# A change to a kernel

A Trainium2 kernel in raw Bass. Each change is traced through the code before it is run; then its result is given, and at the end why.

## The inputs

From the reference program:

~~~python
D_MODEL = 1024
BATCH = 1
SEQ = 1024
DEPTH = 2
GRID_W = 64
N_META = 16
EPS = 1e-6
ATTN_HEADS = 8
ATTN_KV_HEADS = 2
HEAD_DIM = 128
KV_REP = ATTN_HEADS // ATTN_KV_HEADS
ROPE_AXIS_DIM = HEAD_DIM // 2
ROPE_THETA = 10000.0
Q_BLOCK = 128
ATTN_WIDTH = ATTN_HEADS * HEAD_DIM
KV_WIDTH = ATTN_KV_HEADS * HEAD_DIM
S5_WIDTH = D_MODEL
S5_GROUP = 16
S5_GROUPS = S5_WIDTH // S5_GROUP
S5_STATE = 64
EVEN_IN_WIDTH = 2 * ATTN_WIDTH + 2 * KV_WIDTH + 2 * S5_WIDTH
EVEN_SPLITS = (ATTN_WIDTH, ATTN_WIDTH + KV_WIDTH, ATTN_WIDTH + 2 * KV_WIDTH,
               2 * ATTN_WIDTH + 2 * KV_WIDTH, 2 * ATTN_WIDTH + 2 * KV_WIDTH + S5_WIDTH)
MLSTM_WIDTH = 2 * D_MODEL
MLSTM_HEADS = 8
MLSTM_HEAD_V = MLSTM_WIDTH // MLSTM_HEADS
MLSTM_HEAD_QK = MLSTM_HEAD_V // 2
CONV_W = 5
CHUNK = 64
PAD_FRONT = CHUNK - N_META
NEG_BIG = -1e9
N_EVEN = (DEPTH + 1) // 2
N_ODD = DEPTH // 2
kernel_name = 'hybrid_attn_s5_mlstm_encoder'
~~~

The reference program's inputs, by name, type and shape:

~~~text
x: float32 [1, 1024, 1024]
meta_tokens: float32 [16, 1024]
norm_pre: float32 [2, 1024]
norm_post: float32 [2, 1024]
w_in_even: float32 [1, 1024, 4608]
q_norm: float32 [1, 128]
k_norm: float32 [1, 128]
ssm_a_re: float32 [1, 2, 64, 64]
ssm_a_im: float32 [1, 2, 64, 64]
ssm_log_dt: float32 [1, 2, 64]
ssm_b_re: float32 [1, 2, 64, 64, 16]
ssm_b_im: float32 [1, 2, 64, 64, 16]
ssm_c_re: float32 [1, 2, 64, 16, 64]
ssm_c_im: float32 [1, 2, 64, 16, 64]
ssm_d: float32 [1, 1024]
w_glu: float32 [1, 1024, 1024]
b_glu: float32 [1, 1024]
w_out_even: float32 [1, 2048, 1024]
w_in_odd: float32 [1, 1024, 4096]
conv_w: float32 [1, 5, 2048]
conv_b: float32 [1, 2048]
w_q: float32 [1, 8, 256, 128]
w_k: float32 [1, 8, 256, 128]
w_v: float32 [1, 8, 256, 256]
w_igate: float32 [1, 2, 2048, 8]
b_igate: float32 [1, 2, 8]
w_fgate: float32 [1, 2, 2048, 8]
b_fgate: float32 [1, 2, 8]
w_ogate: float32 [1, 2048, 2048]
b_ogate: float32 [1, 2048]
head_norm: float32 [1, 2048]
mlstm_skip: float32 [1, 2048]
w_out_odd: float32 [1, 2048, 1024]
~~~

## The kernel

This version passes the check below. Parts that the changes do not touch are left out, as marked.

~~~python
from contextlib import ExitStack, contextmanager
import math
import numpy as np
import concourse.bass as bass
from concourse import mybir
D = 1024
L = 1040
META = 16
P = 128
KC = D // P
HEADS, KV, HD = 8, 2, 128
G, GP, NS = 64, 16, 64
T = P // GP
CH = L // T
GB = 8
W2 = 2048
MH, MV, MK = 8, 256, 128
# ... lines 18 to 42 left out
    def __init__(self, sem, per=1, credit=0):
        self.sem, self.per, self.credit = sem, per, credit
    def start(self, eng):
        eng.sem_inc(self.sem, self.credit)
    def wait(self, eng, i, k):
        eng.wait_ge(self.sem, i * self.per + (k + self.credit))
class Steps:
    def __init__(self, eng, sem):
        self.eng, self.sem, self.n, self.base = eng, sem, 0, 0
# ... lines 52 to 62 left out
        before = self.n
# ... lines 64 to 68 left out
def trunk(nc, a, out):
    outer = ExitStack()
    Stage.finished = []
    with outer:
# ... lines 73 to 88 left out
        low = Stage(nc, below)
        room = low.sb("room", [P, 2 * D + KC * FIRST_COLS])
        given = dict(w=room[:, 0:2 * D].rearrange("p (b n) -> p b n", b=2),
                     x=[room[:, 2 * D + q * 2 * FIRST_COLS:2 * D + (q + 1) * 2 * FIRST_COLS].rearrange(
# ... lines 93 to 104 stand in the diff
            given["y"] = [keys[:, j // 2, j % 2, :] for j in range(4)]
            spare = t["C"][:, :, :, :].rearrange("p q g n -> p (q g n)")
            given["y"] += [spare[:, j * L:(j + 1) * L] for j in range(2)]
            vt = se.sb("v", [P, NT, KV, HD + 1])
# ... lines 109 to 121 stand in the diff
            units, count = odd_units()
# ... lines 123 to 142 stand in the diff
    def __init__(self, nc, stack):
        self.nc, self.stack, self.sems = nc, stack, []
    def sb(self, name, shape, dtype=F32):
        Stage.count += 1
        return self.stack.enter_context(self.nc.sbuf_tensor(f"{name}_{Stage.count}", shape, dtype))
# ... lines 148 to 150 left out
    def sem(self, name):
        Stage.count += 1
        self.sems.append(self.nc.alloc_semaphore(f"{name}_{Stage.count}"))
        return self.sems[-1]
    def flag(self, name, per=1, credit=0):
        return Signal(self.sem(name), per, credit)
@contextmanager
def stage(nc):
    with ExitStack() as stack:
# ... lines 160 to 166 stand in the diff
def rows_of(region):
# ... lines 168 to 209 left out
    def __init__(self, nc, s, units, raw, loaded, tiles=None):
        assert units % 2 == 0
        self.nc, self.units = nc, units
        self.tiles = tiles or (KC,) * units
        self.raw, self.loaded = raw, loaded
# ... lines 215 to 220 left out
        half = self.tiles[u] // 2
        for part in range(2):
# ... lines 223 to 239 left out
    def product(self, pe, i, u, region, x, first=True, last=True, between=None):
# ... lines 241 to 256 left out
ROWS = []
for _m in (112, 112, 128, 112, 112, 128, 112, 112, 112):
    ROWS.append((sum(n for _, n in ROWS), _m))
FIRST_COLS = 352
EARLY = 2
LAST_ROWS = [(META + i * P, P) for i in range((L - META) // P)]
def load_rows(sp, a, dst, off, m, sem):
    if off < META:
        sp.dma_start(dst[0:META - off, :], a["meta_tokens"][off:META, :]).then_inc(sem, 16)
        sp.dma_start(dst[META - off:m, :], a["x"][0:off + m - META, :]).then_inc(sem, 16)
# ... lines 267 to 273 stand in the diff
    groups = [tiles[g:g + SL] for g in range(0, NTL, SL)]
    NG = len(groups)
    W = max(sum(m for _, m in g) for g in groups)
    more = h is not None
    NORMS = 2 if more else 1
    with stage(nc) as s:
# ... lines 280 to 283 left out
        part = early = s.sb("part", [P, 2, D])
# ... lines 285 to 299 left out
        tile_loaded = [s.sem(f"tile_loaded{b}") for b in range(2)]
# ... lines 301 to 307 stand in the diff
        wv = w_out.rearrange("(k p) n -> k p n", p=P)
        cv = cat.rearrange("k p t -> p k t")
# ... lines 310 to 313 left out
        with nc.Block() as block:
            @block.sync
            def _(sp):
                def load_x(hf, g, q):
                    off, n = group_cols(g)
                    at = hf * NG + g
                    if at and q == 0:
                        sp.wait_ge(xl_done, HK * at)
                    sp.dma_start(xr[q][:, :, 0:n],
                                 cv[:, hf * HK + q * HQ:hf * HK + (q + 1) * HQ, off:off + n]).then_inc(xl[q], 16)
                def load_w(at):
# ... lines 325 to 330 stand in the diff
                    load_w(at)
# ... lines 332 to 338 left out
                load_w(HK)
                load_w(HK + 1)
                for j in range(NORMS):
# ... lines 342 to 347 stand in the diff
                for at in range(HK + 2, 2 * HK):
# ... lines 349 to 352 left out
                if then:
                    win = a["w_in_odd"].rearrange("(k p) n -> p k n", p=P)
                    for u in range(2):
                        then.load(sp, u, win[:, :, u * P:(u + 1) * P])
# ... lines 357 to 362 stand in the diff
                        if more:
                            sp.wait_ge(squared, 2 * t - 2)
                            sp.wait_ge(scaled, t - 1)
                        sp.wait_ge(stored[b], 16 * (t // 2))
                    sp.dma_start(early[0:m, b, :], d["part"][t, 0:m, :]).then_inc(tile_loaded[b], 16)
# ... lines 368 to 373 left out
                for t, (off, m) in enumerate(tiles):
                    sp.wait_ge(made, t + 1)
                    dst = d["res"][off:off + m, :] if more else out[off - META:off - META + m, :]
# ... lines 377 to 387 stand in the diff
                        nc.gpsimd.tensor_tensor(w[1][:, at % HK, cols], wr[:, at % 2, cols],
                                                w[0][:, at % HK, cols].bitcast(F32), ALU.subtract).then_inc(wl_done, 1)
                if then:
# ... lines 391 to 584 left out
    at = 2 * G * GP
# ... lines 586 to 602 left out
        for q, part in enumerate(("re", "im")):
# ... lines 604 to 611 left out
        for q, part in enumerate(("re", "im")):
# ... lines 613 to 616 left out
def complex_table(eng, do, out, tmp, pw, x, sign, groups=GB):
# ... lines 618 to 624 left out
    do(tt(out[:, 0], tmp[:, 0], tmp[:, 1], ALU.subtract))
# ... lines 626 to 632 stand in the diff
        tmp = s.sb("tmp", [P, 2, GB, T, GP])
        wl = s.sb("w_in", [P, GB, 2, P])
# ... lines 635 to 641 stand in the diff
        summed = s.flag("summed", per=GB, credit=GB)
        stored = s.flag("stored", per=GB, credit=GB)
        steps = s.sem("dve_steps")
        uv = d["u"].rearrange("s p g c -> (s p) g c")
        with nc.Block() as block:
            @block.sync
            def _(sp):
# ... lines 649 to 659 stand in the diff
                    sp.dma_start(us[:, g, :], uv[:, g, :]).then_inc(loaded[n % 2], 16)
            @block.vector
            def _(dve):
                do = Steps(dve, steps)
                do.free(nc.vector.memset(t["Z"][:, 0, :, :], 0.0))
                with do.loop((G // GB - EARLY) // 2, 12) as i:
                    for b in range(2):
                        n = i * 2 + b + EARLY
                        turned.wait(dve, n, -4)
# ... lines 669 to 674 left out
            def _(pe):
                turned.start(pe)
                summed.start(pe)
# ... lines 678 to 688 stand in the diff
                            last = nc.tensor.transpose(tp[m % 2][:, n * P:(n + 1) * P],
                                                       table[:, b, q, g].rearrange("p s q -> p (s q)"), c["ident"][:, :])
                        last.then_inc(turned.sem, 1)
                    copied.wait(pe, nb, 4)
                    pe.wait_ge(loaded[b], 16 * (nb // 2 + 1))
                    for g in range(GB):
                        stored.wait(pe, nb, g - 3)
# ... lines 696 to 703 left out
# ... lines 704 to 709 stand in the diff
                        for m in range(4):
                            turned.wait(act, nb, m + 1)
                            summed.wait(act, nb, 2 * m + 2 - GB)
                            nc.scalar.activation(wl[:, 2 * m:2 * m + 2, :, :].rearrange("p g q m -> p (g q m)"),
                                                 tp[m % 2][:, :], ACT.Copy).then_inc(copied.sem, 1)
                        for g in range(GB):
                            summed.wait(act, nb, g + 1)
# ... lines 717 to 721 left out
def s5_scan(nc, gp, t, tmp, steps, turns):
    do = Steps(gp, steps)
    tt = nc.gpsimd.tensor_tensor
    with do.loop(CH // 2, 6) as i:
        for b in range(2):
            now = t["Z"][:, bass.ds(i * 2 + b, 1), :, :]
            nxt = t["Z"][:, bass.ds(i * 2 + (b + 1), 1), :, :].rearrange("p k q g -> p (k q) g")
            gp.sem_inc(turns, 1)
# ... lines 730 to 732 left out
# ... lines 733 to 739 stand in the diff
    NB = G // GB
    with stage(nc) as s:
# ... lines 742 to 744 left out
        table = s.sb("tab", [P, 4, 2, GB, T, GP])
# ... lines 746 to 748 left out
        ys = vt[:, :, :, :].rearrange("p t n f -> p (t n f)")[:, 0:2 * GB * CH].rearrange("p (b g c) -> p b g c", b=2, g=GB)
        ends = [s.ps(f"lags{b}", 512) for b in range(2)]
        zero = [s.ps(f"lag_zero{b}", 512) for b in range(2)]
# ... lines 752 to 757 stand in the diff
        done, y_copied = s.sem("outputs_done"), s.sem("outputs_copied")
        y_stored = given["y_stored"]
# ... lines 760 to 763 left out
        with nc.Block() as block:
            @block.sync
            def _(sp):
# ... lines 767 to 778 left out
# ... lines 779 to 784 stand in the diff
# ... lines 785 to 790 left out
                def load_y(n):
                    sp.wait_ge(y_stored[n % 2], 16 * T * (n // 2 + 1))
# ... lines 793 to 814 left out
            def _(dve):
# ... lines 816 to 841 left out
                def gather(n):
                    if n >= 2:
                        dve.wait_ge(done, (n - 1) * GB)
                    for q in range(2):
# ... lines 846 to 851 stand in the diff
# ... lines 852 to 856 left out
            def _(pe):
                flat = "p t q -> p (t q)"
                def lags(n):
                    for m in range(GB):
# ... lines 861 to 867 stand in the diff
# ... lines 868 to 899 left out
# ... lines 900 to 905 stand in the diff
# ... lines 906 to 933 left out
    def __init__(self, nc, s, tiles, buffers=2):
        self.nc, self.tiles, self.buffers = nc, tiles, buffers
        self.raw = s.sb("w_raw", [P, 2, KC, P])
# ... lines 937 to 941 left out
        half = self.tiles[u] // 2
        for part in range(2):
# ... lines 944 to 948 left out
        half = self.tiles[u] // 2
# ... lines 950 to 952 left out
        tiles, b = slice(part * half, (part + 1) * half), u % self.buffers
        hi, lo, raw = self.hi[:, b, tiles], self.lo[:, b, tiles], self.raw[:, u % 2, tiles]
# ... lines 955 to 958 left out
    def step(self, pe, u, j, k, bank, x, first=True, last=True):
# ... lines 960 to 971 left out
def front_units():
    units = [("u", i) for i in range(KC)]
    for n in range(KV):
        units += [("k", n), ("v", n)]
# ... lines 976 to 982 stand in the diff
# ... lines 983 to 992 left out
    ready = (3, 7, 9)
    HG = GB // 2
# ... lines 995 to 1001 left out
    with stage(nc) as s:
        weights = UnitWeights(nc, s, [KC] * len(units), buffers=3)
# ... lines 1004 to 1012 left out
        more = s.sb("table", [P, 2 * HG * T * GP])
# ... lines 1014 to 1043 left out
        gained, squares, swapped = s.sem("gained"), s.sem("q_squared"), s.sem("swapped")
# ... lines 1045 to 1051 stand in the diff
        uv = d["u"].rearrange("s p g c -> g p s c")
# ... lines 1053 to 1058 left out
        with nc.Block() as block:
# ... lines 1060 to 1194 left out
            def _(act):
# ... lines 1196 to 1303 left out
                        finish(u - 1)
# ... lines 1305 to 1311 stand in the diff
                v = nc.vector
# ... lines 1313 to 1473 left out
                for u, (kind, n) in enumerate(units):
                    if kind in "kq":
                        normalise(u)
                    if kind in "ab":
                        gate(u)
                        for one in made_after[u]:
# ... lines 1480 to 1486 stand in the diff
    WIDE = max(w for _, w, _, _ in PARTS)
# ... lines 1488 to 1494 left out
        at = (n + 2) * NT + (NT * (i + 1) - 1) // PARTS[n % 2][2]
# ... lines 1496 to 1504 left out
               8: ((1, 7),)}
# ... lines 1506 to 1519 stand in the diff
        low, ex, ones_set = s.sem("scores_lowered"), s.sem("exp_done"), s.sem("ones_set")
# ... lines 1521 to 1529 left out
        with nc.Block() as block:
            @block.sync
            def _(sp):
                def load_q(n):
# ... lines 1534 to 1536 left out
                    sp.dma_start(qf[:, cols], d["q"][HEAD[n // 2]][:, cols]).then_inc(ql[n % 2], 16)
                def load_gate(n):
                    cols = columns(n, 1)
                    if n >= 2:
                        sp.wait_ge(stored[n % 2], 16 * (n // 2))
# ... lines 1542 to 1547 stand in the diff
                for n in range(NU):
# ... lines 1549 to 1551 left out
                    sp.wait_ge(yd, DONE[n + 1])
# ... lines 1553 to 1560 stand in the diff
            @block.tensor
# ... lines 1562 to 1690 left out
            def _(dve):
# ... lines 1692 to 1745 left out
                for n in range(LAST + 1):
                    for j in range(NT):
# ... lines 1748 to 1756 left out
                        if n < NU and j:
# ... lines 1758 to 1764 stand in the diff
# ... lines 1765 to 1767 left out
        sg, gate, out = s.sb("sigmoid", [P, 2, L]), s.sb("gate", [P, 2, L]), s.sb("out", [P, 2, L])
        reg = [s.ps(f"r{b}", 1536) for b in range(2)]
        yl = given["y_loaded"]
        gl = [s.sem(f"gate_loaded{b}") for b in range(2)]
# ... lines 1772 to 1778 stand in the diff
        with nc.Block() as block:
            @block.sync
            def _(sp):
                for j in range(KC - 2, KC):
                    sp.wait_ge(given["y_stored"][j % 2], 16 * T * (KC // 2))
                    sp.dma_start(late[:, j % 2, :], yv[j]).then_inc(yl[j], 16)
                for i in range(KC // 2):
                    for b in range(2):
                        if i:
                            weights.load(sp, i, b, glu[:, :, i * 256 + b * P:i * 256 + (b + 1) * P])
                        gated.wait(sp, i, b - 1)
                        sp.dma_start(gate[:, b, :], d["gb"][i * 2 + b]).then_inc(gl[b], 16)
                weights.split.wait(sp, KC // 2, 0)
                w_out = a["w_out_even"].rearrange("(k p) n -> k p n", p=P)
# ... lines 1793 to 1798 stand in the diff
            @block.gpsimd
            def _(gp):
                weights.split_all(gp, KC // 2, c["ones"])
# ... lines 1802 to 1812 left out
            def _(act):
# ... lines 1814 to 1819 left out
                with act.Fori(0, KC // 2) as i:
                    for b in range(2):
                        weights.used.wait(act, i, b + 1)
                        gated.wait(act, i, b - 1)
                        nc.scalar.activation(sg[:, b, :], rows_of(reg[b]), ACT.Sigmoid,
                                             bias=c["cols_a"][:, bass.ds(i * 2 + (c["b_glu"] + b), 1)]
                                             ).then_inc(sig.sem, 1)
# ... lines 1827 to 1834 stand in the diff
# ... lines 1835 to 1839 left out
                for i in range(KC // 2):
                    for b in range(2):
                        dve.wait_ge(gl[b], i * 16 + 16)
# ... lines 1843 to 1851 left out
def odd_units():
    units = []
# ... lines 1854 to 1858 left out
    count = len(units)
# ... lines 1860 to 1866 stand in the diff
    units = listed[0:count]
    at = {unit: u for u, unit in enumerate(units)}
    with stage(nc) as s:
# ... lines 1870 to 1884 left out
        conv, sig, xc_done = s.sem("convolved"), s.sem("sigmoid_done"), s.sem("xc_done")
        xh_hi, xh_lo = s.sem("xc_hi_done"), s.sem("xc_lo_done")
        gate_made, gate_copied = s.sem("gates_made"), s.sem("gates_copied")
# ... lines 1888 to 1894 stand in the diff
# ... lines 1895 to 1898 left out
        with nc.Block() as block:
# ... lines 1900 to 1988 left out
            def _(act):
# ... lines 1990 to 2066 left out
                act.dma_start(d["kt"][MH - 1], kt[:, :, :]).then_inc(kt_stored, 16)
                act.wait_ge(v_stored, 16 * MH)
                for b in range(2):
# ... lines 2070 to 2076 stand in the diff
                v = nc.vector
                do = Steps(dve, steps)
                v.memset(wg[:, :, :], 0.0).then_inc(cleared, 1)
# ... lines 2080 to 2085 stand in the diff
                    for b in range(2):
# ... lines 2087 to 2137 left out
Z_FIRST = 4
O_SLOT = 3
def cell_slots(units):
# ... lines 2141 to 2144 left out
    listed = [(u, p, k) for u in range(Z_FIRST, zs) for p, k in steps]
# ... lines 2146 to 2157 left out
    later = {}
# ... lines 2159 to 2165 stand in the diff
# ... lines 2166 to 2172 left out
    with stage(nc) as s:
        sz = [sz0] + [s.sb(f"sz{n}", [P, 2, L]) for n in range(1, 4)]
# ... lines 2175 to 2202 left out
        kvl = [s.sem(f"kv{b}_loaded") for b in range(2)]
# ... lines 2204 to 2208 left out
        hf_done, hs_done, sq_done = s.sem("hf_done"), s.sem("hs_done"), s.sem("squares_done")
# ... lines 2210 to 2217 stand in the diff
        xl, x_hi, x_lo = [s.sem(f"x_loaded{b}") for b in range(2)], s.sem("x_hi_done"), s.sem("x_lo_done")
# ... lines 2219 to 2241 left out
        with nc.Block() as block:
            @block.sync
            def _(sp):
# ... lines 2245 to 2251 left out
                def load_xc(k):
                    if k == 0:
                        sp.wait_ge(cz_stored[1], 16 * 3)
                    elif k >= 2:
# ... lines 2256 to 2261 stand in the diff
                    sp.dma_start(qk[:, :, :], d["qk"][j].rearrange("n p t -> p n t")).then_inc(qkl, 16)
                    sp.dma_start(bmb[:, :, :], d["bm"][:, j:j + 1, :].rearrange("r h t -> h r t")
                                 .broadcast_to([P, 2, L])).then_inc(bml, 16)
                def store_sz(j):
                    if j >= 2:
                        sp.wait_ge(sz_stored[j % 2], 16 * (j // 2))
# ... lines 2268 to 2303 left out
                for j in range(MH + 1):
                    for k in range(SLOTS):
# ... lines 2306 to 2316 left out
                        if (j, k) in load_in:
# ... lines 2318 to 2326 stand in the diff
                    n = NP * u + p
# ... lines 2328 to 2334 left out
                def update(j, n):
                    m = 2 * N * j + n
                    t = N - n if n < N else n - N
                    rows = TILES[t][1]
                    if n == 0:
                        pe.wait_ge(kvl[j % 2], 32 * (j // 2 + 1))
                    pe.wait_ge(kw_done, m + 1)
                    if m:
                        pe.wait_ge(u_added, m)
                    nc.tensor.matmul(ub[:, 0:VW], kw[0:rows, m % 2, :], v1[j % 2][0:rows, t, :],
                                     start=True, stop=True).then_inc(u_made, 1)
# ... lines 2346 to 2530 left out
            def _(gp):
# ... lines 2532 to 2539 left out
                def scaled_queries(j, t):
                    g, (off, m) = NT * j + t, TILES[t]
                    gp.wait_ge(qe_done, g + 1)
                    if t == 0:
                        gp.wait_ge(qkl, 16 * (j + 1))
                    if g >= 2:
                        gp.wait_ge(h_made, g - 1)
# ... lines 2547 to 2549 left out
                for u in range(2, Z_FIRST + 2):
# ... lines 2551 to 2556 stand in the diff
                        if 0 <= t + 1 < NT:
# ... lines 2558 to 2564 left out
            def _(dve):
# ... lines 2566 to 2668 left out
                for q in range(3):
# ... lines 2670 to 2672 left out
                    if q == 2:
# ... lines 2674 to 2679 stand in the diff
# ... lines 2680 to 2706 left out
                        if j and k in (6, 7):
# ... lines 2708 to 2714 stand in the diff
    at = {unit: first + u for u, unit in enumerate(order)}
    with stage(nc) as s:
        x = [s.sb(n, [P, KC, L], F32R) for n in ("xc_hi", "xc_lo")]
        buf = s.sb("buffer", [P, SLOTS, L])
        og, cz, xc, sz = (buf[:, 2 * n:2 * n + 2, :] for n in range(4))
        reg = [s.ps(f"r{b}", 1536) for b in range(2)]
        xl = [s.sem(f"x_loaded{b}") for b in range(SLOTS)]
# ... lines 2722 to 2728 stand in the diff
            @block.sync
            def _(sp):
                def operands(n):
                    o = seq[n]
# ... lines 2733 to 2738 stand in the diff
                    if u >= 2:
                        weights.load(sp, first + u, wog[half, :, :, o * P:(o + 1) * P])
                    if half == 1:
                        operands(seq.index(o))
                w_out = a["w_out_odd"].rearrange("(k p) n -> k p n", p=P)
                hh = d["hh"].rearrange("k p t -> p k t")
                sp.wait_ge(made, 4)
# ... lines 2746 to 2757 left out
            def _(pe):
                for o, half in order:
                    n = seq.index(o)
                    for p in range(NP):
                        if n >= 2 and (half == 0 or o < 2):
                            pe.wait_ge(read, NP * (n - 2) + p + 1)
                        for k in range(KC):
                            if (o, half) == (2, 1):
                                pe.wait_ge(x_lo, k + 1)
                            weights.step(pe, at[o, half], p, k, reg[o % 2][:, 512 * p:512 * p + 512],
                                         pair(x if half else h), first=(half == 0 or o < 2), last=(half == 1))
            @block.scalar
            def _(act):
                for k in range(KC):
                    act.dma_start(buf[:, k, :], d["xc"][KC + k]).then_inc(xl[k], 16)
                for k in range(KC):
                    act.wait_ge(xl[k], 16)
                    nc.scalar.activation(x[0][:, k, :], buf[:, k, :], ACT.Copy).then_inc(x_hi, 1)
                act.wait_ge(x_lo, KC)
                for n, o in enumerate(seq):
                    for p, (off, m) in enumerate(PIECES):
# ... lines 2779 to 2784 left out
                        if p == 0 and n >= 2:
                            act.wait_ge(stored[o % 2], 16 * (n // 2))
                        nc.scalar.activation(og[:, o % 2, off:off + m], src,
# ... lines 2788 to 2795 stand in the diff
# ... lines 2796 to 2824 left out
    half = HD // 4
    for f in range(HD):
        first = f % (2 * half) < half
# ... lines 2828 to 2865 left out
~~~

## The check

Each version is built for the chip and then run in the instruction-level simulator with its race detector on. The run must end, and the outputs must be finite and agree with the reference within bounds. A version can fail by a data race, a semaphore race, a deadlock, NaN or inf, wrong values, a read of memory that it has not written, or a refusal by the build. The simulator fills memory that was never written with NaN and refuses most reads of bytes that still belong to an earlier tile.

## Change 1, to the kernel above

~~~diff
--- before.py
+++ after.py
@@ -93,12 +93,19 @@
                          "p (k m) -> p k m", k=2) for q in range(4)],
                      w_loaded=[low.sem(f"w_loaded{b}") for b in range(2)],
                      x_loaded=[low.sem(f"x_loaded{b}") for b in range(4)],
-                     raw=room[:, 0:2 * KC * P].rearrange("p (b k n) -> p b k n", b=2, k=KC),
-                     raw_loaded=[[low.sem(f"raw_loaded{b}{part}") for part in range(2)] for b in range(2)],
-                     y_loaded=[low.sem(f"y_loaded{j}") for j in range(KC)],
-                     y_stored=[low.sem(f"outputs_stored{b}") for b in range(2)])
+                     raw=room[:, 0:2 * KC * P].rearrange("p (b k n) -> p b k n", b=2, k=KC))
+        glu_stored = [low.flag(f"glu_stored{b}", per=16, credit=16) for b in range(2)]
+        res_stored = [low.sem(f"res_stored{b}") for b in range(2)]
+        kt_stored = low.sem("kt_stored")
+        sz_stored, cz_stored = ([low.sem(f"{n}_stored{b}") for b in range(2)] for n in ("sz", "cz"))
+        hh_stored = [low.sem(f"hh_stored{b}") for b in range(2)]
         with ExitStack() as even:
             se = Stage(nc, even)
+            given.update(raw_loaded=[[se.sem(f"raw_loaded{b}{part}") for part in range(2)] for b in range(2)],
+                         y_loaded=[se.sem(f"y_loaded{j}") for j in range(KC)],
+                         y_stored=[se.sem(f"outputs_stored{b}") for b in range(2)])
+            gates_stored = [se.sem(f"gates_stored{b}") for b in range(2)]
+            heads_stored = [se.sem(f"heads_stored{b}") for b in range(2)]
             t = s5_tensors(se, room)
             keys = se.sb("keys", [P, 2, KV, L])
             kr = keys[:, 0, :, :].bitcast(F32R), keys[:, 1, :, :].bitcast(F32R)
@@ -109,13 +116,15 @@
             with ExitStack() as with_h:
                 sh = Stage(nc, with_h)
                 h = [sh.sb(n, [P, KC, L], F32R) for n in ("h_hi", "h_lo")]
-                front(nc, a, c, d, h, t, kr, vt)
+                front(nc, a, c, d, h, t, kr, vt, gates_stored)
             with ExitStack() as with_z:
                 t["Z"] = Stage(nc, with_z).sb("Z", [P, CH + 1, 2, G])
-                s5_states(nc, c, d, t)
-                heads(nc, c, d, kr, vt, t)
-                s5_outputs(nc, a, c, d, t, vt, given)
-            s5_glu(nc, a, c, d, given)
+                s5_states(nc, c, d, t, gates_stored)
+                heads(nc, c, d, kr, vt, t, gates_stored, heads_stored)
+                s5_outputs(nc, a, c, d, t, vt, given, heads_stored)
+            Stage.finished += se.sems
+            s5_glu(nc, a, c, d, given, heads_stored, glu_stored)
+            given["ready"] = [[], [(glu_stored[b].sem, glu_stored[b].credit + 16 * (KC // 2)) for b in range(2)]]
         with ExitStack() as with_h:
             sh = Stage(nc, with_h)
             h = [sh.sb(n, [P, KC, L], F32R) for n in ("h_hi", "h_lo")]
@@ -123,20 +132,22 @@
             weights = UnitWeights(nc, sh, [2 if kind in "qk" else KC for kind, _, _ in units] + [KC] * (4 * KC - 2))
             shared = with_h.enter_context(ExitStack())
             sums = Stage(nc, shared).ps("sums", 2048)
-            project_rows(nc, a, d, c, a["w_out_even"], d["cat"], 0, ROWS, h=h, given=given, then=weights, then_sums=sums)
+            project_rows(nc, a, d, c, a["w_out_even"], d["cat"], 0, ROWS, given, res_stored, h=h, then=weights, then_sums=sums)
             hs = room[:, 0:NT * MV].rearrange("p (t v) -> p t v", t=NT)
             sz0 = room[:, NT * MV:NT * MV + 2 * L].rearrange("p (b n) -> p b n", b=2)
             flat = hs[0:40, :, :].rearrange("p t v -> p (t v)")
             raw = flat[:, 0:L], flat[:, L:2 * L]
-            conv_gates(nc, a, c, d, h, weights, units, count, raw, sz0, sums)
+            conv_gates(nc, a, c, d, h, weights, units, count, raw, sz0, sums, kt_stored, res_stored)
             shared.close()
-            mlstm_z(nc, a, c, d, h, weights, units[count:], count, hs, raw, sz0)
+            mlstm_z(nc, a, c, d, h, weights, units[count:], count, hs, raw, sz0, kt_stored, sz_stored, cz_stored)
             given = dict(w=given["w"], x=[room[:, 2 * D + q * 768:2 * D + (q + 1) * 768] for q in range(3)],
                          w_loaded=[low.sem(f"w_loaded{b}") for b in range(2)],
                          x_loaded=[low.sem(f"x_loaded{b}") for b in range(4)])
             given["x"] = [x.rearrange("p (k m) -> p k m", k=2) for x in given["x"]]
-            ogate(nc, a, c, d, h, weights, len(units), sz0, given)
-        project_rows(nc, a, d, c, a["w_out_odd"], d["hh"], 1, LAST_ROWS, out=out, given=given)
+            given["ready"] = [[(hh_stored[b], 16 * count) for b in range(2)] for count in (KC // 2, KC)]
+            given["res_ready"] = [(res_stored[0], 16 * ((len(ROWS) + 1) // 2)), (res_stored[1], 16 * (len(ROWS) // 2))]
+            ogate(nc, a, c, d, h, weights, len(units), sz0, given, sz_stored, cz_stored, hh_stored)
+        project_rows(nc, a, d, c, a["w_out_odd"], d["hh"], 1, LAST_ROWS, given, [low.sem(f"out_stored{b}") for b in range(2)], out=out)
 class Stage:
     count = 0
     finished = []
@@ -160,7 +171,7 @@
         s = Stage(nc, stack)
         yield s
         Stage.finished += s.sems
-        if len(Stage.finished) > 50:
+        if len(Stage.finished) > 100:
             nc.clear_and_free_semaphores(Stage.finished)
             nc.all_engine_barrier()
             Stage.finished = []
@@ -267,7 +278,7 @@
         return 32
     sp.dma_start(dst[0:m, :], a["x"][off - META:off - META + m, :]).then_inc(sem, 16)
     return 16
-def project_rows(nc, a, d, c, w_out, cat, layer, tiles, given, out=None, h=None, then=None, then_sums=None):
+def project_rows(nc, a, d, c, w_out, cat, layer, tiles, given, stored, out=None, h=None, then=None, then_sums=None):
     HK, SL, HQ = KC, 3, 2
     NQ = HK // HQ
     NTL = len(tiles)
@@ -301,7 +312,6 @@
         gain_loaded = s.sem("gain_loaded")
         added, squared, rooted = s.sem("parts_added"), s.sem("squares_summed"), s.sem("root_done")
         made = s.sem("rows_made")
-        stored = [s.sem(f"stored{b}") for b in range(2)]
         scaled, turned = s.sem("rows_scaled"), s.sem("rows_turned")
         hi_done, lo_done = s.sem("h_hi_done"), s.sem("h_lo_done")
         steps = s.sem("dve_steps")
@@ -325,6 +335,8 @@
                     if at >= 2:
                         sp.wait_ge(wl_done, 2 * (at - 1))
                     sp.dma_start(wr[:, at % 2, :], wv[at]).then_inc(wl[at % 2], 16)
+                for sem, count in given["ready"][0]:
+                    sp.wait_ge(sem, count)
                 for q in range(len(given["x"]), NQ):
                     load_x(0, 0, q)
                 for at in range(2, 6):
@@ -342,6 +354,8 @@
                     name, at = (("norm_post", layer), ("norm_pre", layer + 1))[j]
                     sp.dma_start(gain[:, j, :], a[name][at * D:(at + 1) * D].unsqueeze(0).broadcast_to([P, D])
                                  ).then_inc(gain_loaded, 16)
+                for sem, count in given["ready"][1]:
+                    sp.wait_ge(sem, count)
                 for g in range(2):
                     for q in range(NQ):
                         load_x(1, g, q)
@@ -357,6 +371,9 @@
                 def fetch(t):
                     off, m = tiles[t]
                     b = t % 2
+                    if not more and t == 0:
+                        for sem, count in given["res_ready"]:
+                            sp.wait_ge(sem, count)
                     sp.wait_ge(part_stored[b], 16 * len(range(b, NTL, 2)))
                     if t >= 2:
                         sp.wait_ge(added, 2 * t - 2)
@@ -377,11 +394,15 @@
                     sp.dma_start(dst, resid[0:m, t % 2, :]).then_inc(stored[t % 2], 16)
                     if t + 2 < NTL:
                         fetch(t + 2)
-                sp.wait_ge(stored[0], 16 * ((NTL + 1) // 2))
-                sp.wait_ge(stored[1], 16 * (NTL // 2))
+                if not more:
+                    sp.wait_ge(stored[0], 16 * ((NTL + 1) // 2))
+                    sp.wait_ge(stored[1], 16 * (NTL // 2))
             @block.gpsimd
             def _(gp):
                 for at in range(2 * HK):
+                    if at == HK // 2:
+                        for sem, count in given["ready"][1]:
+                            gp.wait_ge(sem, count)
                     gp.wait_ge(wh_done, at + 1)
                     for n in range(2):
                         cols = slice(n * 512, n * 512 + 512)
@@ -626,7 +647,7 @@
     do.free(tt(tmp[:, 0], p(0), y(1 if sign > 0 else 2), ALU.mult))
     do(tt(tmp[:, 1], p(1), y(0), ALU.mult))
     return tt(out[:, 1], tmp[:, 0], tmp[:, 1], ALU.add if sign > 0 else ALU.subtract)
-def s5_states(nc, c, d, t):
+def s5_states(nc, c, d, t, gates_stored):
     with stage(nc) as s:
         us = s.sb("us", [P, G, CH])
         table = s.sb("tab", [P, 2, 2, GB, T, GP])
@@ -635,7 +656,7 @@
         tp = [s.ps(f"tp{b}", 512) for b in range(2)]
         zp = [s.ps(f"zp{b}", 512) for b in range(4)]
         loaded = [s.sem(f"u_loaded{b}") for b in range(2)]
-        tab_loaded = s.sem("table_loaded")
+        tab_loaded = [s.sem(f"table_half{half}_loaded") for half in range(2)]
         built = s.flag("table_built")
         turned = s.flag("turned", per=4, credit=8)
         copied = s.flag("weights_copied", per=4, credit=4)
@@ -649,11 +670,14 @@
                 for n in range(G // GB):
                     if n < EARLY:
                         if n:
-                            sp.wait_ge(tab_loaded, 16 * n)
+                            for half in range(2):
+                                sp.wait_ge(tab_loaded[half], 16 * n)
                         if n >= 2:
                             sp.wait_ge(turned.sem, turned.per * (n - 1) + turned.credit)
-                        sp.dma_start(table[:, n % 2].rearrange("p q g s f -> p (q g s f)"),
-                                     d["tab_in"][n].rearrange("p q h x -> p (q h x)")).then_inc(tab_loaded, 16)
+                        for half in range(2):
+                            g = slice(half * GB // 2, (half + 1) * GB // 2)
+                            sp.dma_start(table[:, n % 2, :, g].rearrange("p q g s f -> p q (g s f)"),
+                                         d["tab_in"][n][:, :, half, :]).then_inc(tab_loaded[half], 16)
                     if n >= 2:
                         sp.wait_ge(loaded[n % 2], 16 * (n // 2))
                     g = slice(n * GB, (n + 1) * GB)
@@ -678,11 +702,11 @@
                 f, r = slice(0, NS), slice(NS, P)
                 for nb in range(G // GB):
                     b = nb % 2
-                    if nb < EARLY:
-                        pe.wait_ge(tab_loaded, 16 * (nb + 1))
-                    else:
+                    if nb >= EARLY:
                         built.wait(pe, nb - EARLY, 1)
                     for m in range(4):
+                        if nb < EARLY and m % 2 == 0:
+                            pe.wait_ge(tab_loaded[m // 2], 16 * (nb + 1))
                         copied.wait(pe, nb, m - 1)
                         for n in range(4):
                             g, q = 2 * m + n // 2, n % 2
@@ -704,6 +728,8 @@
             def _(act):
                 copied.start(act)
                 stored.start(act)
+                for b in range(2):
+                    act.wait_ge(gates_stored[b], 16 * HEADS)
                 with act.Fori(0, G // GB // 2) as i:
                     for b in range(2):
                         nb = i * 2 + b
@@ -733,7 +759,7 @@
             gp.sem_inc(turns, 1)
             do(tt(nxt, nxt, tmp[:, :, 1, :], ALU.add))
 TABLE_STEPS = 4 + 2 * 6
-def s5_outputs(nc, a, c, d, t, vt, given):
+def s5_outputs(nc, a, c, d, t, vt, given, heads_stored):
     BACK = (T - 1) * GP
     K = 2 * BACK + GP
     HALF = GB // 2
@@ -752,6 +778,7 @@
         yp = [s.ps(f"yp{b}", 512) for b in range(4)]
         u_loaded = [s.sem(f"u_loaded{b}") for b in range(2)]
         tab_loaded, set_apart = [s.sem(f"table_loaded{b}") for b in range(4)], s.sem("b_set_apart")
+        first_half = s.sem("first_half_loaded")
         gathered = [s.sem(f"states_gathered{b}") for b in range(2)]
         lag, lag_copied = s.sem("lags_done"), s.sem("lags_copied")
         windowed = [s.sem(f"windows_loaded{b}") for b in range(2)]
@@ -779,6 +806,11 @@
                 def load_table(n):
                     if n >= 4:
                         sp.wait_ge(done, (n - 3) * GB)
+                    if n == 0:
+                        for half in range(2):
+                            sp.dma_start(table[:, 0, :, half * HALF:(half + 1) * HALF].rearrange("p q g s f -> p q (g s f)"),
+                                         d["tab"][0][:, :, half, :]).then_inc((first_half, tab_loaded[0])[half], 16)
+                        return
                     sp.dma_start(table[:, n % 4].rearrange("p q g s f -> p (q g s f)"),
                                  d["tab"][n].rearrange("p q h x -> p (q h x)")).then_inc(tab_loaded[n % 4], 16)
                 for n in range(2):
@@ -846,6 +878,8 @@
                         ins = v.tensor_copy(rhs[f, n % 2, :, q, :],
                                             t["Z"][f, 0:CH, q, n * GB:(n + 1) * GB].rearrange("p c g -> p g c"))
                     ins.then_inc(gathered[0], 1)
+                for b in range(2):
+                    dve.wait_ge(heads_stored[b], 16 * HEADS)
                 gather(0)
                 for n in range(NB):
                     lags(n)
@@ -861,7 +895,12 @@
                         h, at = m // HALF, m % HALF
                         if m == 0:
                             pe.wait_ge(set_apart, n + 1)
-                            pe.wait_ge(tab_loaded[n % 4], 16 * (n // 4 + 1))
+                            if n == 0:
+                                pe.wait_ge(first_half, 16)
+                            else:
+                                pe.wait_ge(tab_loaded[n % 4], 16 * (n // 4 + 1))
+                        if n == 0 and m == HALF:
+                            pe.wait_ge(tab_loaded[0], 16)
                         if at == 0:
                             if n:
                                 pe.wait_ge(lag_copied, 2 * n - 1 + h)
@@ -900,6 +939,8 @@
             def _(gp):
                 rows = slice(NS, P)
                 gp.wait_ge(set_apart, 2)
+                for b in range(2):
+                    gp.wait_ge(heads_stored[b], 16 * HEADS)
                 for n in range(NB):
                     if n >= 2:
                         gp.wait_ge(done, (n - 1) * GB)
@@ -976,7 +1017,7 @@
     for j in range(HEADS):
         units += [("q", j), ("a", j), ("b", j)]
     return units
-def front(nc, a, c, d, h, t, kr, vt):
+def front(nc, a, c, d, h, t, kr, vt, g_stored):
     NB, NTL, NP = 3, len(ROWS), len(PIECES)
     HALF = HD // 4
     units = front_units()
@@ -1045,7 +1086,7 @@
         ss, root, normed = s.sem("squares_added"), s.sem("q_root_done"), s.sem("normed")
         k_hi, n_stored = s.sem("k_hi"), s.sem("q_stored")
         v_copied, v_turned, v_out = s.sem("v_copied"), s.sem("v_turned"), s.sem("v_out")
-        sig, gated, g_stored = s.sem("sigmoid_done"), s.sem("gated"), [s.sem(f"gate_stored{b}") for b in range(2)]
+        sig, gated = s.sem("sigmoid_done"), s.sem("gated")
         tabled, tab_stored = s.sem("table_built"), [s.sem(f"table_stored{b}") for b in range(2)]
         steps = s.sem("dve_steps")
         win = a["w_in_even"].rearrange("(k p) n -> p k n", p=P)
@@ -1305,7 +1346,6 @@
                 finish(len(units) - 1)
                 for b in range(2):
                     act.wait_ge(u_stored[b], 16 * GB * (KC // 2))
-                    act.wait_ge(g_stored[b], 16 * HEADS)
                 act.wait_ge(n_stored, 16 * HEADS)
             @block.vector
             def _(dve):
@@ -1480,7 +1520,7 @@
                             build(one)
                     if kind == "v":
                         lower_key(n)
-def heads(nc, c, d, kr, vt, t):
+def heads(nc, c, d, kr, vt, t, gates_stored, stored):
     REP = HEADS // KV
     NU, NB = 2 * HEADS, 3
     HEAD = [i + g * REP for i in range(REP) for g in range(KV)]
@@ -1506,14 +1546,14 @@
     with stage(nc) as s:
         qf = s.sb("q", [P, L])
         q = s.sb("q_hi", [P, L], F32R), s.sb("q_lo", [P, L], F32R)
-        gate = s.sb("gate", [P, L])
         sb = s.sb("prob", [P, NB, NT, WIDE])
         top, peak = s.sb("top", [P, WIDE]), s.sb("peak", [P, 5])
         o_raw, o_row, inv = s.sb("o_raw", [P, 2, HD + 1]), s.sb("o_row", [P, 3, HD]), s.sb("inv", [P, 4])
         scan_tmp = s.sb("scan", [P, 2, 2, G])
+        gate = s.sb("gate", [P, L])
         reg = ([s.ps(f"long{b}", 1024) for b in range(2)], [s.ps(f"short{b}", 512) for b in range(2)])
         ob = [s.ps(f"o{b}", 512) for b in range(2)]
-        ql, gl, stored = ([s.sem(f"{x}{b}") for b in range(2)] for x in ("q_loaded", "gate_loaded", "y_stored"))
+        ql, gl = ([s.sem(f"{x}{b}") for b in range(2)] for x in ("q_loaded", "gate_loaded"))
         hid, q_done = s.sem("q_hi_done"), s.sem("q_split")
         sc, kept, raised = s.sem("scores_done"), s.sem("scores_kept"), s.sem("maximum_raised")
         tt, found, sp_done = s.sem("maximum_turned"), s.sem("maximum_found"), s.sem("maximum_spread")
@@ -1542,6 +1582,9 @@
                     sp.dma_start(gate[:, cols], d["ga"][HEAD[n // 2]][:, cols]).then_inc(gl[n % 2], 16)
                 for n in range(2):
                     load_q(n)
+                    if n == 0:
+                        for b in range(2):
+                            sp.wait_ge(gates_stored[b], 16 * HEADS)
                     load_gate(n)
                 load_q(2)
                 load_q(3)
@@ -1553,8 +1596,6 @@
                     sp.dma_start(d["cat"][HEAD[n // 2]][:, cols], gate[:, cols]).then_inc(stored[n % 2], 16)
                     if n + 2 < NU:
                         load_gate(n + 2)
-                for b in range(2):
-                    sp.wait_ge(stored[b], 16 * HEADS)
             @block.gpsimd
             def _(gp):
                 s5_scan(nc, gp, t, scan_tmp, scan_steps, scan_turns)
@@ -1758,7 +1799,7 @@
                             higher(n, j)
                         if j == 5 and n + 1 < NU:
                             rest(n + 1)
-def s5_glu(nc, a, c, d, given):
+def s5_glu(nc, a, c, d, given, heads_stored, stored):
     with stage(nc) as s:
         weights = Weights(nc, s, 2, given["raw"], given["raw_loaded"])
         yr = [s.sb(n, [P, KC, L], F32R) for n in ("y_hi", "y_lo")]
@@ -1772,7 +1813,6 @@
         hid, lod = s.sem("hi_done"), s.sem("lo_done")
         sig = s.flag("sigmoid_done", per=2, credit=2)
         gated = s.flag("gated", per=2, credit=2)
-        stored = [s.flag(f"stored{b}", per=16, credit=16) for b in range(2)]
         steps = s.sem("dve_steps")
         yv = d["y"].rearrange("(j g) p s c -> j (g p) (s c)", j=KC)
         glu = a["w_glu"].rearrange("(k p) n -> p k n", p=P)
@@ -1793,6 +1833,8 @@
                 cat = d["cat"].rearrange("k p t -> p k t")
                 for b in range(2):
                     sp.dma_start(given["w"][:, b, :], w_out[b]).then_inc(given["w_loaded"][b], 16)
+                for b in range(2):
+                    sp.wait_ge(heads_stored[b], 16 * HEADS)
                 for q in range(4):
                     k = slice(q * KC // 4, (q + 1) * KC // 4)
                     sp.dma_start(given["x"][q], cat[:, k, 0:FIRST_COLS]).then_inc(given["x_loaded"][q], 16)
@@ -1827,8 +1869,6 @@
                     for b in range(2):
                         gated.wait(act, i, b + 1)
                         act.dma_start(d["cat"][i * 2 + (KC + b)], out[:, b, :]).then_inc(stored[b].sem, 16)
-                for b in range(2):
-                    stored[b].wait(act, KC // 2, 0)
             @block.vector
             def _(dve):
                 gated.start(dve)
@@ -1860,7 +1900,7 @@
     units += [("z", i, b) for i in range(1, MH) for b in range(2)]
     return units + [("o", MH, 0), ("o", MH, 1)], count
 KEY_STEPS = (1, 3, 20)
-def conv_gates(nc, a, c, d, h, weights, listed, count, raw, sz0, sums):
+def conv_gates(nc, a, c, d, h, weights, listed, count, raw, sz0, sums, kt_stored, res_stored):
     EDGE = CONV // 2
     N = NT - 1
     F, B = slice(0, MH), slice(32, 40)
@@ -1888,7 +1928,7 @@
         ktt, ktc = s.sem("kt_turned"), s.sem("kt_copied")
         z_done = s.sem("z_done")
         rows_zero = s.sem("rows_zero")
-        v_stored, kt_stored = s.sem("stored_v"), s.sem("stored_kt")
+        v_stored = s.sem("stored_v")
         qk_stored = [s.sem(f"stored_{n}") for n in "qk"]
         xc_stored = [s.sem(f"stored_xc{b}") for b in range(2)]
         steps = s.sem("dve_steps")
@@ -2070,7 +2110,6 @@
                     act.wait_ge(xc_stored[b], 16 * (MH // 2))
                 for r in range(2):
                     act.wait_ge(qk_stored[r], 16 * MH)
-                act.wait_ge(kt_stored, 16 * MH)
                 act.wait_ge(gate_copied, 2)
             @block.vector
             def _(dve):
@@ -2080,6 +2119,8 @@
                 for r in range(2):
                     ins = v.memset(raw[r], 0.0)
                 ins.then_inc(rows_zero, 1)
+                dve.wait_ge(res_stored[0], 16 * ((len(ROWS) + 1) // 2))
+                dve.wait_ge(res_stored[1], 16 * (len(ROWS) // 2))
                 do.free(v.memset(vs[:, N, :], 0.0))
                 do.free(v.memset(kt[:, N, :], 0.0))
                 for q in range(2):
@@ -2159,7 +2200,7 @@
     for (u, p), (j, k) in ends.items():
         later.setdefault((j, k + 1) if k + 1 < slots else (j + 1, 0), []).append((u, p))
     return fill, ends, later, tail
-def mlstm_z(nc, a, c, d, h, weights, units, first, hs, raw, sz0):
+def mlstm_z(nc, a, c, d, h, weights, units, first, hs, raw, sz0, kt_stored, sz_stored, cz_stored):
     LS, WS, FLOOR = 0, 1, 2
     R = 40
     F, B = slice(0, MH), slice(32, 40)
@@ -2210,8 +2251,6 @@
         root_done, scaled, turned = s.sem("root_done"), s.sem("h_scaled"), s.sem("h_turned")
         tanh_done, z_read = s.sem("tanh_done"), s.sem("z_read")
         cz_done, tails_done = s.sem("cz_done"), s.sem("tails_done")
-        sz_stored = [s.sem(f"sz_stored{b}") for b in range(2)]
-        cz_stored = [s.sem(f"cz_stored{b}") for b in range(2)]
         steps, asteps = s.sem("dve_steps"), s.sem("act_steps")
         win = a["w_in_odd"].rearrange("(k p) n -> p k n", p=P)
         wog = a["w_ogate"].rearrange("(k p) n -> p k n", p=P)
@@ -2256,6 +2295,8 @@
                         sp.wait_ge(x_lo, k - 1)
                     sp.dma_start(sz[1][:, k % 2, :], d["xc"][k]).then_inc(xl[k % 2], 16)
                 def load_kv(j):
+                    if j == MH - 1:
+                        sp.wait_ge(kt_stored, 16 * MH)
                     sp.dma_start(v1[j % 2][:, :, 0:MV], d["v"][j]).then_inc(kvl[j % 2], 16)
                     sp.dma_start(kt[j % 2][:, :, :], d["kt"][j]).then_inc(kvl[j % 2], 16)
                 def load_rows_of(j):
@@ -2318,9 +2359,6 @@
                             load_w(load_in[j, k])
                         if (j, k) in stored_in:
                             store_sz(stored_in[j, k])
-                for b in range(2):
-                    sp.wait_ge(sz_stored[b], 16 * (MH // 2))
-                    sp.wait_ge(cz_stored[b], 16 * (MH // 2))
             @block.tensor
             def _(pe):
                 def z_step(u, p, k):
@@ -2551,6 +2589,7 @@
                     for part in range(2):
                         weights.split_half(gp, first + u, part, c["ones"])
                 gp.wait_ge(once, 16)
+                gp.wait_ge(kt_stored, 16 * MH)
                 for j in range(MH):
                     for k in range(SLOTS):
                         t = k - N
@@ -2674,6 +2713,7 @@
                         do.free(v.memset(v1[1][:, :, MV:VW], 1.0))
                     v.tensor_copy(cols[0:TILES[N][1], N, q, 0:R], view[0:TILES[N][1], N, :]).then_inc(cols_done, 1)
                 dve.wait_ge(endl, 32)
+                dve.wait_ge(kt_stored, 16 * MH)
                 for j in range(MH + 1):
                     for k in range(SLOTS if j < MH else N):
                         t = k - N
@@ -2708,7 +2748,7 @@
                             gate(j - 1, k - 6)
                         if j == MH - 1 and 1 <= k <= KC:
                             low(k - 1)
-def ogate(nc, a, c, d, h, weights, first, sz0, given):
+def ogate(nc, a, c, d, h, weights, first, sz0, given, sz_stored, cz_stored, stored):
     NP, NO, SLOTS = len(PIECES), 2 * KC, 8
     order = [(2, 0), (3, 0), (2, 1), (3, 1), (0, 1), (1, 1)] + [(o, half) for o in range(4, NO) for half in range(2)]
     seq = [2, 3, 0, 1] + list(range(4, NO))
@@ -2722,7 +2762,7 @@
         x_hi, x_lo = s.sem("x_hi_done"), s.sem("x_lo_done")
         read, added = s.sem("piece_read"), s.sem("halves_added")
         taken = [s.sem(f"gated_loaded{b}") for b in range(2)]
-        made, stored = s.sem("hh_made"), [s.sem(f"hh_stored{b}") for b in range(2)]
+        made = s.sem("hh_made")
         steps = s.sem("dve_steps")
         wog = a["w_ogate"].rearrange("(h k p) n -> h p k n", p=P, k=KC)
         with nc.Block() as block:
@@ -2733,6 +2773,10 @@
                     sp.wait_ge(x_lo, KC)
                     if n >= 2:
                         sp.wait_ge(made, n - 1)
+                    if n == 0:
+                        for b in range(2):
+                            sp.wait_ge(sz_stored[b], 16 * (MH // 2))
+                            sp.wait_ge(cz_stored[b], 16 * (MH // 2))
                     for dst, src in ((cz, "cz"), (xc, "xc"), (sz, "sz")):
                         sp.dma_start(dst[:, o % 2, :], d[src][o]).then_inc(taken[o % 2], 16)
                 for u, (o, half) in enumerate(order):
@@ -2788,8 +2832,6 @@
                                              ACT.Sigmoid, bias=c["col"]("b_ogate", o)).then_inc(read, 1)
                     act.wait_ge(made, n + 1)
                     act.dma_start(d["hh"][o], og[:, o % 2, :]).then_inc(stored[o % 2], 16)
-                for b in range(2):
-                    act.wait_ge(stored[b], 16 * KC)
             @block.vector
             def _(dve):
                 v = nc.vector
~~~

### Trace

1. The hunks, in order.
   - trunk: `raw_loaded`, `y_loaded` and `y_stored` move to `se`. New semaphores are `glu_stored`, `res_stored`, `kt_stored`, `sz_stored`, `cz_stored`, `hh_stored`, `out_stored` (in `low`), `gates_stored` and `heads_stored` (in `se`). `given["ready"]` and `given["res_ready"]` are added.
   - stage: the clearing threshold goes from 50 to 100.
   - project_rows: `stored` becomes a parameter, waits on `ready` are added on sp and gpsimd, and the final wait is kept only for the last layer.
   - s5_states: the table arrives in two halves, and ACT waits for the gates.
   - s5_outputs: table 0 arrives in two halves, and DVE and gpsimd wait for `heads_stored`.
   - front, heads, s5_glu, conv_gates, mlstm_z, ogate: closing waits for stores are removed. `gate` in heads moves behind `scan_tmp`. Waits are added on sp in heads and s5_glu, on DVE in conv_gates, on sp, gpsimd and DVE in mlstm_z, and on sp in ogate.

2. Are the moved semaphores cleared too early? `Stage.finished += se.sems` stands before s5_glu, but clearing happens only at a stage exit, glu's own at the earliest. By then sp has waited for `heads_stored` and `y_stored`, and ACT in s5_states for `gates_stored`. The new cross-stage semaphores read later are in `low`, whose list is never added to `finished` in the printed lines. For a total, at most 100 finished ones plus one stage and `low` are live, against the 256 on the core, of which some are reserved. No fault is visible.

3. Half tables in s5_states. Half 0 fills groups 0 to 3 and half 1 groups 4 to 7, 512 elements per q on both sides. PE uses `g = 2 * m + n // 2`. Trips m=0,1 touch groups 0 to 3 after `tab_loaded[0]`, and m=2,3 touch 4 to 7 after `tab_loaded[1]`. For nb=1 the wait is 32 on each, and sp issues load 1 only after both stand at 16. DVE's rebuild for n=2 waits for 4*2-4+8=12, which is credit 8 plus the four turns of nb=0. These agree.

4. Half table in s5_outputs. `first_half` gets 16 and `tab_loaded[0]` gets 16 from the second half. At n=0 PE waits for the first at m=0 and the second at m=HALF=4. At n=4 it wants 32, which is 16 from half 1 and 16 from load 4. Any reader on another engine would lie in left-out lines; the printed reader is closed by `if n == 0 and m == HALF`.

5. `ready` counts. Glu: `stored.wait(.., KC//2, 0)` gave 4*16+0+16=80, and the new tuple gives 16+64=80. Half 0 of `cat` comes from heads, and glu's sp waits for 16*8 on both before loading. Half 1 is read after `ready[1]`.
   For `hh`, 64 on each parity is meant to cover o=0..7. ACT waits for `stored[o % 2]` at 16*(n//2) before reusing a parity, so one store per semaphore is in flight and 64 cannot be met by mixed partial counts. The DRAM order holds. `res_ready` is 80 and 64 for nine tiles, also right.

6. Removing the closing waits also leaves SBUF sources being read after the stage frees them. Front to s5_states: ACT waits before writing `wl`, but sp and DVE write other buffers at once. Where front's gate buffers lie is in left-out lines. The same holds for heads to s5_outputs (`gate` was moved for it), glu to project_rows, rows to conv_gates, and kt to mlstm_z. The offsets cannot be formed, so these stay open without a finding.

7. mlstm_z to ogate can be formed better. The first buffers of mlstm_z's stage are `sz[1]`, `sz[2]`, `sz[3]`, each [P, 2, 1040] fp32 = 8320 bytes, at stage offsets 0, 8320 and 16640. `sz[0]` is `sz0` in `room`. ogate opens its stage over the same enclosing `h` and `weights`, and its first buffers are `x`, 33280 bytes each, then `buf`, also 33280. So `x[0]` covers offsets 0 to 33280, which includes all of `sz[1..3]`.

8. Which source do the last stores read? `load_xc(0)` writes `sz[1]` and first waits for `cz_stored[1]` at 48, the third odd store, j=5. Since 5 % 4 = 1, this fits a rotation over four buffers in which the stores of j read `sz[j % 4]`. Then j=6 and j=7 read `sz[2]` and `sz[3]`. The store lines themselves are left out, so this is an inference.
   It can be tested by space. ogate's stage spans 66560+33280=99840 bytes. Below it lie `room` (4864*4=19456), `h` (66560) and the weights (8192 raw plus 16384, taking two buffers): 110592 bytes. Usable SBUF is about 208 KiB = 212992, so 102400 less the constants remain. Nearly any source buffer of mlstm_z's own stage therefore lies under `x` or `buf`.

9. Who orders ogate's writes after those stores? The removed lines were `sp.wait_ge(sz_stored[b], 16 * (MH // 2))` and its `cz` twin at the end of sp. The new ones are in `operands`, under `if n == 0`, after `sp.wait_ge(x_lo, KC)`. They guard the DRAM reads and the reloads of `cz`, `xc` and `sz`.
   ACT's stream in ogate begins with `act.dma_start(buf[:, k, :], d["xc"][KC + k])` with no wait, for k=0..7. Then come `act.wait_ge(xl[k], 16)` and the activation into `x[0][:, k, :]`. For k=0, bytes 0 to 4160 are written. For k=4 and 5, bytes 16640 to 24960 are written, exactly `sz[3]`. For k=7, bytes 29120 to 33280 are written. None of these follows a wait on `sz_stored` or `cz_stored` in ogate. Indeed `x_lo` reaches KC only after the whole of `x` is written, and sp looks at the stores only after that.

10. Could the stage boundary close it? It orders engines, but does not wait for SP's stores in flight here; what orders those is the completion semaphore, as the Trainium skill's page "DMA: Bandwidth & Descriptors" says of DMAs. An earlier wait inside mlstm_z for the full 64 would close it. The printed `store_sz` waits only for 16*(j//2), at j=7 for 48, leaving the fourth store of each parity. A hidden wait in left-out lines remains possible.

11. Weighing. Counts, halves and DRAM orders hold. The strongest suspicion is the SBUF handover from mlstm_z to ogate: by the printed lines, ACT's DMA into `buf` and its writes to `x[0]` are unordered with the last `sz`/`cz` stores still reading those bytes. The handovers of step 6 are weaker candidates of the same kind, met earlier if real. A detector would report this as a data race even when timing leaves the values right. The forecast is a data race, with room left for hidden waits or placement.

Verdict before the run: it fails with a data race (chance of passing: 30 in 100).

### Result

The version failed with a data race.

~~~text
RaceCondition: Single-core race (core 0)
WRITE(xc_hi_388) without proper synchronization with prior op READ(sz2_309) that updates cz_stored0_25 to 64, but this WRITE only waited on cz_stored0_25 >= 48. The prior op is SDMA packets on HWDGE queue of SP (qSPDynamicHW) engines 0,1,2,3,4,5,6,7,8,9,10,11,12,13,14,15 (#600 on engine 0).
Prior Instruction I-17900 :  SP DMACopy wait:S[cz_stored0_25]>=48 out=[dt.float32@cz_d_set+1597440:[[1040, 128], [133120, 2], [1, 1040]]] in=[dt.float32@sz2_309_set:[[2080, 128], [1040, 2], [1, 1040]]] queue=qSPDynamicHW mode=Copy oob_is_err=True cce_op=AluOpType.bypass single_packet=False ant_dge_precooked=True  update:S[cz_stored0_25]+=16
Current Instruction I-26763 : ACT Activation wait:S[x_loaded2_395]>=16 out=[dt.float32r@xc_hi_388_set+2080:[[8320, 128], [1, 1040]]] in=[dt.float32@buffer_390_set+2080:[[8320, 128], [1, 1040]], 0, 1, 0] func=ActivationFunctionType.Copy  update:S[x_hi_done_401]++1
~~~

## Trying a fix

Step 9 found this fault. The READ of `sz2_309` is the j=6 `cz` store (1597440 / 133120 = 12), which raises `cz_stored0_25` to 64; the `xc_hi_388` WRITE is ACT's k=2 copy (2080 / 1040). ACT needs the full counts before its first DMA into `buf`.

~~~diff
--- before.py
+++ after.py
@@ -2813,4 +2813,7 @@
             @block.scalar
             def _(act):
+                for b in range(2):
+                    act.wait_ge(sz_stored[b], 16 * (MH // 2))
+                    act.wait_ge(cz_stored[b], 16 * (MH // 2))
                 for k in range(KC):
                     act.dma_start(buf[:, k, :], d["xc"][KC + k]).then_inc(xl[k], 16)
~~~

ACT now holds its DMAs into `buf` and copies into `x[0]` until both parities of both stores reach 64. All those stores are issued in `mlstm_z`, so no deadlock follows, and no space is added. The low half in `x[1]` likely follows `x_hi`. The main risk is a hidden second race at the handover from `ogate` to the last `project_rows`, whose `hh` stores may still read `og`. Chance of passing: 66 in 100.

The patched version passed the check.

The run confirms that ACT's waits close the race; the version was not run on a chip. The patch cures it but orders more than was shown to be needed. "before its first DMA into `buf`" is earlier than was shown to be needed: by the trace's sizes `buf` starts at 66560 and `sz[3]` ends at 24960, so for the `cz` stores a wait before the copies into `x[0]` is enough. The overlap of those DMAs with the stores is given up.

## Why change 1 failed

Bytes of a closed stage may be written again only after the DMAs that read them have finished reading, whichever engine writes them. For a compute write such as ACT's copy, the full increment shows that, as the Trainium skill's page "DMA: Bandwidth & Descriptors" states. Before the change, SP's closing waits in `mlstm_z` held the stage's end until then.

On a chip a late store could read overwritten bytes and put wrong data into `cz`; not run.

The trace in hindsight. The forecast was right. Steps 7 to 9 decided it, and the message confirms the layout and step 8's inferred source `sz[j % 4]` for j = 6.

Step 11 is false in part, for the `cz` stores: "ACT's DMA into `buf`" was set against stores "still reading those bytes". By the trace's own sizes `buf` lies wholly above `sz[1..3]`, and the message names only `x[0]`. The source of the `sz` stores is in left-out lines, so for them the claim about `buf` stays open.

The handovers of step 6 stay in the patched version, so the detector accepts them. Some of their waits are printed, such as `res_stored` on DVE in `conv_gates` and `kt_stored` in `mlstm_z`; what protects the other writers, a wait or the placement, is not in the printed lines.

Step 2's total is incomplete: it leaves out the semaphores of `se`, 18 of which are printed. The build did not refuse the version, so nothing came of it. The message shows that the hidden wait that step 10 allowed for is missing for `cz_stored[0]`.

To carry over. When a closing wait for stores moves into the next stage, check every engine that first writes the reused SBUF bytes, ACT here, and not only the queue that reloads the stored DRAM data.
